# Two layers of attention, gated linear attention and routed expert MLPs

A Trainium2 kernel in raw Bass, and a series of changes to it. Each change is traced through the code, then its result is given.

For each of two layers the tensor engine runs the projections, attention, gated linear attention and router, and then passes over `PAIRS` = 8 pairs of experts. `sp` streams weights into the six-slot `ring`: dense units first, then six units per expert pair, of which units 0 to 3 hold gate and up weights and units 4 and 5 hold down weights. The first three units of pair 4 go to `more` and `mixer` instead of the ring. Within a pair PE gathers token columns through PSUM into `hg`, sums gate and up in `ps` banks 0 and 1, and applies the down weights and a scatter, while the scalar engine copies and takes sigmoids and the vector engine multiplies and adds the results. Every hand-over is ordered by semaphores; most of the expert ones are raised once to 1 before the passes and then counted per pair.

## The inputs

The reference program's inputs, by name, type and shape:

~~~text
x_prompt: float32 [1, 128, 1024]
x_sample: float32 [1, 128, 1024]
cache_k: float32 [1, 2, 128, 2, 64]
cache_v: float32 [1, 2, 128, 2, 64]
state_gla: float32 [1, 2, 2, 4, 64, 128]
c: float32 [1, 1024]
c_ctx: float32 [1024]
norm1: float32 [2, 1024]
norm2: float32 [2, 1024]
w_ada: float32 [2, 1024, 6144]
b_ada: float32 [2, 6144]
w_in: float32 [2, 1024, 4384]
q_norm: float32 [2, 64]
k_norm: float32 [2, 64]
gla_w2: float32 [2, 2, 16, 256]
gla_b: float32 [2, 2, 256]
gla_norm: float32 [2, 128]
w_pa: float32 [2, 512, 1024]
w_pb: float32 [2, 512, 1024]
w_out: float32 [2, 1024, 1024]
router_w: float32 [1024, 16]
router_bias: float32 [16]
w_gate: float32 [2, 16, 1024, 512]
w_up: float32 [2, 16, 1024, 512]
w_down: float32 [2, 16, 512, 1024]
~~~

## The kernel

This version passes the check below. Parts that the changes do not touch are left out, as marked.

~~~python
from contextlib import ExitStack
import numpy as np
import concourse.bass as bass
from concourse import mybir
F32 = mybir.dt.float32
I32 = mybir.dt.int32
ALU = mybir.AluOpType
ACT = mybir.ActivationFunctionType
AX = mybir.AxisListType.X
P = 128
T = 128
S = 2
NT = S * T
LAYERS = 2
D = 1024
KT = D // P
HD = 64
HEADS = 8
KVH = 2
G = HEADS // KVH
ROPE_THETA = 10000.0
GRID_W = 64
GH = 4
DK = 64
DV = 128
RANK = 16
NE = 16
NG = 4
EPG = NE // NG
FE = 512
FT = FE // P
EPS = 1e-6
NEG = -3.0e38
Q0, K0, V0, GQ0, GK0, GV0, GG0, LR0, GA0, GB0 = 0, 512, 640, 768, 1024, 1280, 1792, 2304, 2336, 3360
IN_W = 4384
EXP_LN = "natural_log_exp_and_others"
RSQ = 5
SQUARES = 2 + KT
TMW = LR0
IN_UNITS = [(0, 512), (512, 512), (1024, 512), (1536, 512), (2048, 288)]
GATE_UNITS = [(GA0, 512), (GA0 + 512, 512), (GB0, 512), (GB0 + 512, 512)]
RING = 6
UNIT = 4096
ADA = 12
SLOTS = 64
PAIRS = NE // 2
MORE_PAIR = 4
MORE = (0, 1, 2)
LEVELS = 7
LV_COLS = LEVELS * T
KE_DVE = 2
D_W = LV_COLS + 2 * T
CONSTS = [("ident", P), ("ones", P), ("before", P), ("slot", SLOTS), ("cos", HD), ("sin", HD), ("order_g", NG),
          ("order_e", NE), ("dec_f", D_W), ("dec_b", D_W), ("mask", LV_COLS + T)]
PARAMS = [("cond", KT * S), ("b_ada", LAYERS * 48), ("norm1", LAYERS * KT), ("norm2", LAYERS * KT),
          ("bias_r", NE), ("w_r", KT * 32)]
LPARAMS = [("state", GH * DV), ("ck", P), ("cv", P), ("w2", 2 * GH * DK), ("qn", HD), ("kn", HD), ("gln", DV)]
def offsets(parts):
    at, out = 0, {}
    for name, n in parts:
        out[name] = (at, n)
        at += n
    return out, at
CO, CW = offsets(CONSTS)
C_LATE = CO["dec_f"][0]
PO, PW = offsets(PARAMS)
LO, LW = offsets(LPARAMS)
HOLE = ("none", 0)
def fill_list(l):
    gates = [("gate", c) for c in range(8)]
    ada = [("ada", a) for a in range(ADA)]
    pa = [("pa", m) for m in range(4)]
    if l + 1 < LAYERS:
        return gates + [ada[4], HOLE, pa[0], HOLE, pa[1], HOLE, ada[5], HOLE, pa[2], HOLE, pa[3], ada[6], ada[7], ada[8],
                        ada[9], ada[10], ada[11]]
    return gates + [HOLE, HOLE, ada[6], HOLE, pa[0], HOLE, pa[1], HOLE, pa[2], HOLE, pa[3], HOLE, ada[7], HOLE, ada[8],
                    ada[9]]
def early_units(l):
    return [4, 5] if l else []
def window(l):
    return [(l + 1, a) for a in range(4)] if l + 1 < LAYERS else [(l, ADA - 2), (l, ADA - 1)]
def ada_before_experts(l):
    return ADA * (l + 1) if l + 1 < LAYERS else ADA * (l + 1) - 2
EARLY = 1
def dense_order():
    out = [(0, "ada", a) for a in range(4)]
    for l in range(LAYERS):
        out += [(l, "ada", a) for a in early_units(l)]
        out += [(l, "in", n) for n in range(len(IN_UNITS))]
        for kind, n in fill_list(l):
            if kind == "ada" or (kind, n) == ("pa", 0):
                out.append((l, kind, n))
            elif kind == "gate" and n % 2 == 0:
                out.append((l, "gates", n // 2))
        out += [(l, "pb", 0), (l, "out", 0), (l, "out", 1)]
        out += [(ll, "ada", a) for ll, a in window(l)]
    return out
ORDER = dense_order()
PLACE = {key: n for n, key in enumerate(ORDER)}
BEFORE = [PLACE[(w[0], "ada", w[1])] + 1 for w in (window(l)[-1] for l in range(LAYERS))]
def build(nc, xT, consts, params, lparams, w_ada, w_in, w_pa, w_pb, w_out, w_gate, w_up, w_down,
          yT, new_k, new_v, new_state):
    ctx = ExitStack()
    with ctx:
        def sb(name, shape, dt=F32):
            return ctx.enter_context(nc.sbuf_tensor(name, shape, dt))
        def sem(name):
            return ctx.enter_context(nc.semaphore(name))
# ... lines 109 to 129 left out
        ps = ctx.enter_context(nc.psum_tensor("ps", [P, 8, 512], F32))
# ... lines 131 to 140 left out
        def C(name):
            at, n = CO[name]
            return cst[:, at:at + n]
        def PR(name):
            at, n = PO[name]
            return par[:, at:at + n]
        def LP(name):
            at, n = LO[name]
            return lpar[:, at:at + n]
        ident, ones = C("ident"), C("ones")
        BIG_RMS = (rs[:, :], qk2[:, 0, :, :].rearrange("p a t -> p (a t)"), qk2[:, 1, :, :].rearrange("p a t -> p (a t)"))
        QK_RMS = (sm[:, 32:52], sm[:, 64:84], sm[:, 84:104])
        GLA_RMS = (sm[:, 52:56], sm[:, 104:108], sm[:, 108:112])
# ... lines 154 to 157 left out
        tmf = tm[:, :, :].rearrange("p s n -> p (s n)")
        hg = tmf[:, 0:1024].rearrange("p (k n) -> p k n", k=KT)
        yy = tmf[:, 1024:2048]
        eg = tmf[:, 2048:2560].rearrange("p (a n) -> p a n", a=2)
# ... lines 162 to 171 left out
        in_x, in_c, in_d, in_p, in_lp = sem("in_x"), sem("in_c"), sem("in_d"), sem("in_p"), sem("in_lp")
        dense_full = [sem(f"dense_full{u}") for u in range(RING)]
        m_silu, m_shift = [[sem(f"{n}{l}") for l in range(LAYERS)] for n in ("m_silu", "m_shift")]
        moe_full = [[sem(f"moe_full{l}_{u}") for u in range(RING)] for l in range(LAYERS)]
        more_full = [[sem(f"more_full{l}_{u}") for u in MORE] for l in range(LAYERS)]
        cond_exp, cs_ready, zeroed = sem("cond_exp"), sem("cs_ready"), sem("zeroed")
        ada_rows, ada_copied, ada_cols, ada_mod = sem("ada_rows"), sem("ada_copied"), sem("ada_cols"), sem("ada_mod")
        sq_act, sq_dve, ssum, xr_ready = sem("sq_act"), sem("sq_dve"), sem("ssum"), sem("xr_ready")
        gain_ready = sem("gain_ready")
        var_ready, rsq_ready = sem("var_ready"), sem("rsq_ready")
        h_dve, h_act = sem("h_dve"), sem("h_act")
        proj, proj_copied, proj_lr, lr_copied = sem("proj"), sem("proj_copied"), sem("proj_lr"), sem("lr_copied")
        la_mm, la_min, la_ln, la_ready = sem("la_mm"), sem("la_min"), sem("la_ln"), sem("la_ready")
        gg_exp, gg_ready = sem("gg_exp"), sem("gg_ready")
        k_normed, qk_ready = sem("k_normed"), sem("qk_ready")
        att_t, att_copied = sem("att_t"), sem("att_copied")
        scored, maxed, exped, normed = sem("scored"), sem("maxed"), sem("exped"), sem("normed")
        prob_t, prob_copied, att_o, att_o_copied = sem("prob_t"), sem("prob_copied"), sem("att_o"), sem("att_o_copied")
        gate_mm, gate_exp, gate_sig = sem("gate_mm"), sem("gate_exp"), sem("gate_sig")
        g_t, g_copied, g_dec, g_exp = sem("g_t"), sem("g_copied"), sem("g_dec"), sem("g_exp")
        g_qe, g_ke, g_lev, g_st, g_o, g_o_copied = (sem("g_qe"), sem("g_ke"), sem("g_lev"), sem("g_st"), sem("g_o"),
                                                    sem("g_o_copied"))
        g_kt, g_kt_copied, g_sf_copied = sem("g_kt"), sem("g_kt_copied"), sem("g_sf_copied")
        g_normed, g_nt, g_nt_copied = sem("g_normed"), sem("g_nt"), sem("g_nt_copied")
        pa_mm, pa_used, pb_mm, merged = sem("pa_mm"), sem("pa_used"), sem("pb_mm"), sem("merged")
        out_mm, x_mid, x_done = sem("out_mm"), sem("x_mid"), sem("x_done")
        r_rows, r_copied, r_sum = sem("r_rows"), sem("r_copied"), sem("r_sum")
        r_log, r_exp_in, h2_t, h2_copied = sem("r_log"), sem("r_exp_in"), sem("h2_t"), sem("h2_copied")
        sel_ready, pos_mm, routed = sem("sel_ready"), sem("pos_mm"), sem("routed")
        def per_layer(name):
            return [sem(f"{name}{l}") for l in range(LAYERS)]
        m_onehot, m_gather, m_hg = per_layer("m_onehot"), per_layer("m_gather"), per_layer("m_hg")
        m_gwt, m_gwt_copied, m_sig = per_layer("m_gwt"), per_layer("m_gwt_copied"), per_layer("m_sig")
        m_gu = [[sem(f"m_gu{l}_{half}") for half in range(2)] for l in range(LAYERS)]
        m_dn = [[sem(f"m_dn{l}_{half}") for half in range(2)] for l in range(LAYERS)]
        m_act, m_at, m_at_copied = per_layer("m_act"), per_layer("m_at"), per_layer("m_at_copied")
        m_dy, m_y, m_scat, m_x = per_layer("m_dy"), per_layer("m_y"), per_layer("m_scat"), per_layer("m_x")
        kv_out, st_out, y_out = sem("kv_out"), sem("st_out"), sem("y_out")
        dve_step, act_step, pool_step = sem("dve_step"), sem("act_step"), sem("pool_step")
        def unit_src(key):
            _, kind, n = key
            l = key[0]
            rows = lambda w: w.rearrange("(k p) n -> p k n", p=P)
            if kind == "ada":
                return rows(w_ada[l])[:, :, n * 512:(n + 1) * 512]
            if kind in ("in", "gates"):
                at, w = (IN_UNITS if kind == "in" else GATE_UNITS)[n]
                return rows(w_in[l])[:, :, at:at + w]
            if kind == "out":
                return rows(w_out[l])[:, :, n * 512:(n + 1) * 512]
            return rows({"pa": w_pa, "pb": w_pb}[kind][l])
        def unit(key):
            n = PLACE[key]
            kts = 4 if key[1] in ("pa", "pb") else KT
            w = IN_UNITS[key[2]][1] if key[1] == "in" else UNIT // kts
            return ring[:, n % RING, 0:kts * w].rearrange("p (k n) -> p k n", k=kts), n
        def expert_space(l, u, in_more):
            if in_more and u in MORE:
                return (more[:, 0, :], more[:, 1, :], mixer[:, NT:NT + UNIT])[u]
            return ring[:, (BEFORE[l] + u) % RING, :]
        def gu_unit(l, half, e, in_more):
            return expert_space(l, 2 * half + e, in_more).rearrange("p (j k n) -> p j k n", j=2, k=KT)
        def down_unit(l, half):
            return expert_space(l, 4 + half, False).rearrange("p (e k n) -> p e k n", e=2, k=FT // 2)
        def used(n):
            l, kind, i = ORDER[n]
            return {"ada": (ada_rows, ADA * l + i + 1),
                    "in": (proj, 10 * l + 2 * i + 2),
                    "gates": (gate_mm, 8 * l + 2 * i + 2),
                    "pa": (pa_mm, 4 * l + 4), "pb": (pb_mm, 4 * l + 4), "out": (out_mm, KT * l + 4 * i + 4)}[kind]
        block = ctx.enter_context(nc.Block())
        @block.sync
        def _(sp):
            sp.dma_start(par[:, :], params).then_inc(in_p, 16)
            sp.dma_start(x[:, :, :], xT).then_inc(in_x, 16)
            sp.dma_start(cst[:, 0:C_LATE], consts[:, 0:C_LATE]).then_inc(in_c, 16)
            def expert_unit(l, pr, u, full, in_more=False):
                for j in range(2):
                    if u < 4:
                        hh, e = u // 2, u % 2
                        src = (w_gate, w_up)[j][l, bass.ds(pr * 2 + e, 1)].rearrange("o (k p) n -> p (o k) n", p=P)
                        src, dst = src[:, :, hh * 256:(hh + 1) * 256], gu_unit(l, hh, e, in_more)[:, j]
                    else:
                        src = w_down[l, bass.ds(pr * 2 + j, 1)].rearrange("o (k p) n -> p (o k) n", p=P)
                        src, dst = src[:, 2 * (u - 4):2 * (u - 4) + 2, :], down_unit(l, u - 4)[:, j]
                    sp.dma_start(dst, src).then_inc(full, 16)
            def pair(l, pr, waits, first=0):
                for u in range(first, RING):
                    sp.wait_ge(*waits[u])
                    expert_unit(l, pr, u, moe_full[l][u])
            def more_unit(l, u):
                expert_unit(l, MORE_PAIR, u, more_full[l][u], True)
            def expert_use(l, q):
                return [(m_gu[l][0], q + 1)] * 2 + [(m_gu[l][1], q + 1)] * 2 + [(m_dn[l][0], q + 1), (m_dn[l][1], q + 1)]
            def pass_end(l, q):
                m = len(MORE)
                pair(l, MORE_PAIR, expert_use(l, q + MORE_PAIR), m)
                pair(l, MORE_PAIR + 1, expert_use(l, q + MORE_PAIR)[:m] + expert_use(l, q + MORE_PAIR + 1)[m:])
                with sp.Fori(MORE_PAIR + 2, PAIRS) as pr:
                    pair(l, pr, expert_use(l, q + pr))
            n = 0
            for l in range(LAYERS):
                while n < BEFORE[l]:
                    dst, _ = unit(ORDER[n])
                    if n >= RING:
                        sp.wait_ge(*used(n - RING))
                    if l and n - BEFORE[l - 1] < RING:
                        sp.wait_ge(*expert_use(l - 1, passes * PAIRS)[n - BEFORE[l - 1]])
                    sp.dma_start(dst, unit_src(ORDER[n])).then_inc(dense_full[n % RING], 16)
                    n += 1
                    if n == RING:
                        sp.dma_start(cst[:, C_LATE:CW], consts[:, C_LATE:CW]).then_inc(in_d, 16)
                sp.wait_ge(merged, 4 * (l + 1))
                more_unit(l, 0)
                more_unit(l, 2)
                pair(l, 0, [used(n - RING + u) for u in range(RING)])
                sp.wait_ge(h2_t, 4 * (l + 1))
                more_unit(l, 1)
                with sp.Fori(1, MORE_PAIR) as pr:
                    pair(l, pr, expert_use(l, pr))
                pass_end(l, 0)
                sp.wait_ge(routed, l + 1)
                passes = sp.snap(sp.value_load(npass[0:1, l:l + 1], min_val=1, max_val=4))
                with sp.If(passes - 1):
                    with sp.Fori(1, passes) as pss:
                        sp.wait_ge(m_gu[l][1], pss * PAIRS)
                        for u in MORE:
                            more_unit(l, u)
# ... lines 300 to 308 left out
        def _(pe):
            def full(*key):
                w, n = unit(key)
                pe.wait_ge(dense_full[n % RING], 16 * (n // RING + 1))
                return w
            def ada_a(l, a):
                w = full(l, "ada", a)
                if l or a:
                    pe.wait_ge(ada_copied, l * ADA + a)
                for k in range(KT):
                    j = 32 * (k % 4)
                    mm = pe.matmul(ps[j:j + 32, 7, :], cs[:, k, :], w[:, k, :], start=k < 4, stop=k >= 4)
                mm.then_inc(ada_rows, 1)
            def ada_b(l, a):
                pe.wait_ge(ada_copied, l * ADA + a + 1)
                if l or a:
                    pe.wait_ge(ada_mod, l * ADA + a)
                for i in range(4):
                    mm = pe.transpose(ps[:, 6, i * P:(i + 1) * P], adarow[:, i * P:(i + 1) * P], ident)
                mm.then_inc(ada_cols, 1)
# ... lines 329 to 351 left out
            def flush():
                while late:
                    ada_b(*late.pop())
# ... lines 355 to 365 left out
            def norm_sum(k0, k1):
                for k in range(k0, k1):
                    mm = pe.matmul(ps[:, 0, 0:NT], ones, h[:, k, :], start=k == 0, stop=k == KT - 1)
                if k1 == KT:
                    mm.then_inc(ssum, 1)
            def norm_sum_mid(l, k):
                pe.wait_ge(sq_act, SQUARES * l + 3 + k)
                norm_sum(k, k + 1)
# ... lines 374 to 376 left out
            for l in range(LAYERS):
# ... lines 378 to 469 left out
                def gla_in(i):
                    s, hh = i // GH, i % GH
                    n = 8 * l + i
                    if i:
# ... lines 474 to 476 left out
                    for j, at in enumerate((GQ0, GK0)):
                        for d in range(2):
                            mm = pe.matmul(ps[d * DK:(d + 1) * DK, 4, j * T:(j + 1) * T],
                                           tm[:, s, at + hh * DK:at + (hh + 1) * DK], ident, start=True, stop=True)
                    mm.then_inc(g_t, 1)
                    if i:
                        pe.wait_ge(g_exp, n)
                    last = ((512, 512, 0),) if s == 0 else ((512, 384, 0), (LV_COLS + T, T, 384))
                    for half, parts in enumerate((((0, 512, 0),), last)):
                        for at, w, to in parts:
                            for d, dec in enumerate((C("dec_f"), C("dec_b"))):
                                mm = pe.matmul(ps[d * DK:(d + 1) * DK, half, to:to + w],
                                               la[:, s, d * GH * DK + hh * DK:d * GH * DK + (hh + 1) * DK],
                                               dec[:, at:at + w], start=True, stop=True)
                    mm.then_inc(g_dec, 1)
# ... lines 492 to 503 left out
                def gla_keys(i):
                    pe.wait_ge(g_copied, 8 * l + i + 2)
                    pe.transpose(ps[:, 4, 384:512], kst[:, :], ident).then_inc(g_kt, 1)
                def gla_out(i):
                    s, hh = i // GH, i % GH
                    n = 8 * l + i
                    pe.wait_ge(g_st, n + 1)
# ... lines 511 to 513 left out
                    if s == 0:
                        pe.wait_ge(g_kt_copied, 4 * l + i + 1)
                    val = tm[:, s, GV0 + hh * DV:GV0 + (hh + 1) * DV]
                    mm = pe.matmul(ps[:, 4, 256:384], st[:, :], val, start=True, stop=s == 0)
                    if s:
                        mm = pe.matmul(ps[:, 4, 256:384], qin[:, :], LP("state")[:, hh * DV:(hh + 1) * DV],
                                       start=False, stop=True)
                    else:
# ... lines 522 to 553 left out
                for b in range(KT):
# ... lines 555 to 557 left out
                    for k in range(KT):
                        if b == 0 and k % 2 == 0:
                            pe.wait_ge(merged, 4 * l + k // 2 + 1)
                        mm = pe.matmul(ps[:, 4 + b % 4, (b // 4) * NT:(b // 4 + 1) * NT], w[:, k, (b % 4) * P:(b % 4 + 1) * P],
# ... lines 562 to 574 left out
                    j = 32 * (k % 4)
                    mm = pe.matmul(ps[j:j + 32, 1, 0:NT], PR("w_r")[:, k * 32:(k + 1) * 32], h[:, k, :],
                                   start=k < 4, stop=k >= 4)
                mm.then_inc(r_rows, 1)
                for b in range(4):
                    for j in range(4):
                        s, k = (4 * b + j) // KT, (4 * b + j) % KT
                        mm = pe.transpose(ps[:, 2 + b, j * P:(j + 1) * P], h[:, k, s * T:(s + 1) * T], ident)
                    mm.then_inc(h2_t, 1)
                    if b == 0:
                        pe.wait_ge(r_copied, l + 1)
                        for s in range(S):
                            mm = pe.transpose(ps[:, 1, NT + s * T:NT + (s + 1) * T], rrow[:, s * T:(s + 1) * T], ident)
                        mm.then_inc(r_log, 1)
                ada_b(*win[1])
                for w in win[2:3]:
                    ada_a(*w)
                pe.wait_ge(sel_ready, l + 1)
                sel = rt[:, 0, :, :]
                for s in range(S):
                    if s:
                        pe.matmul(ps[:, 1, 64 + NE:64 + 2 * NE], ones, sel[:, 0, :], start=True, stop=False)
                    pe.matmul(ps[:, 1, 64 + s * NE:64 + (s + 1) * NE], C("before"), sel[:, s, :], start=s == 0, stop=True)
                for s in range(S):
                    mm = pe.matmul(ps[:, 1, 128:128 + NE], ones, sel[:, s, :], start=s == 0, stop=s == 1)
                mm.then_inc(pos_mm, 1)
                if win[2:]:
                    ada_b(*win[2])
                    ada_a(*win[3])
                    ada_b(*win[3])
                pe.wait_ge(h2_copied, 4 * (l + 1))
                pe.wait_ge(routed, l + 1)
                passes = pe.snap(pe.value_load(npass[0:1, l:l + 1], min_val=1, max_val=4))
                for s_ in (m_gather[l], m_gwt[l], *m_gu[l], m_at[l], *m_dn[l], m_scat[l]):
                    pe.sem_inc(s_, 1)
                pe.wait_ge(ada_mod, ada_before_experts(l) + len(win))
                def gather(pss, pr, b):
                    if b == 0:
                        pe.wait_ge(m_onehot[l], pss * PAIRS + pr + 2)
                    for j in range(4):
                        for s in range(S):
                            k = 4 * b + j
                            mm = pe.matmul(ps[:, 4 + b, j * P:(j + 1) * P], h2tok[:, s, k * P:(k + 1) * P], gg[:, s, :],
                                           start=s == 0, stop=s == 1)
                    mm.then_inc(m_gather[l], 1)
                def turn_gates(q):
                    pe.wait_ge(m_gwt_copied[l], q + 1)
                    for s in range(S):
                        mm = pe.transpose(ps[:, 7, s * P:(s + 1) * P], gw[:, s, :], ident)
                    mm.then_inc(m_gwt[l], 1)
                def expert_pair(pss, pr, in_more=False, later=False, last=False):
                    q = pss * PAIRS + pr
                    for half in range(2):
                        pe.wait_ge(m_act[l], q * 2 + 1)
                        for e in range(2):
                            u = 2 * half + e
                            if u not in MORE:
                                pe.wait_ge(moe_full[l][u], q * 32 + 32)
                            elif in_more:
                                pe.wait_ge(more_full[l][u], pss * 32 + 32)
                            else:
                                loads = pr if later else pr + 1
                                pe.wait_ge(moe_full[l][u], pss * (32 * (PAIRS - 1)) + loads * 32)
                        for k in range(KT):
                            if half == 0 and k in (0, 4):
                                pe.wait_ge(m_hg[l], q * 2 + 2 + k // 4)
                            for e in range(2):
                                r = e * SLOTS
                                mm = pe.matmul(ps[r:r + SLOTS, half, :].rearrange("p (j n) -> p j n", j=2), hg[:, k, r:r + SLOTS],
                                               gu_unit(l, half, e, in_more)[:, :, k, :], start=k == 0, stop=k == KT - 1)
                        mm.then_inc(m_gu[l][half], 1)
                    pe.wait_ge(m_x[l], q * 4 + 1)
                    pe.wait_ge(m_y[l], q * 2 + 1)
                    def down(k, n):
                        for e in range(2):
                            r = e * SLOTS
                            mm = pe.matmul(ps[r:r + SLOTS, 2 + n, :], at_[:, k, r:r + SLOTS],
                                           down_unit(l, k // 2)[:, e, k % 2, n * 512:(n + 1) * 512],
                                           start=k == 0, stop=k == FT - 1)
                        return mm
                    for half in range(2):
                        pe.wait_ge(m_act[l], q * 2 + 2 + half)
                        pe.wait_ge(m_at_copied[l], q * 2 + 1 + half)
                        for j in range(2):
                            mm = pe.transpose(ps[:, 6, (2 * half + j) * P:(2 * half + j + 1) * P],
                                              aa[:, half, j * P:(j + 1) * P], ident)
                        mm.then_inc(m_at[l], 1)
                        if not last:
                            gather(pss, pr + 1, half)
                        pe.wait_ge(m_at_copied[l], q * 2 + 2 + half)
                        pe.wait_ge(moe_full[l][4 + half], q * 32 + 32)
                        if half == 0:
                            for k in range(2):
                                for n in range(2):
                                    mm = down(k, n)
                            mm.then_inc(m_dn[l][0], 1)
                        else:
                            for n in range(2):
                                down(2, n)
                                down(3, n).then_inc((m_dy[l], m_dn[l][1])[n], 1)
                    if not last:
                        turn_gates(q + 1)
                        pe.wait_ge(m_hg[l], q * 2 + 5)
                    pe.wait_ge(m_gwt_copied[l], q + 2)
                    for f in range(4):
# ... lines 680 to 683 left out
                        for j in range(2):
                            k = 2 * f + j
                            mm = pe.matmul(ps[:, 4 + f % 2, j * NT:(j + 1) * NT], yy[:, k * P:(k + 1) * P], gwt,
                                           start=True, stop=True)
                        mm.then_inc(m_scat[l], 1)
                with pe.Fori(0, passes) as pss:
                    pe.wait_ge(m_x[l], pss * (PAIRS * 4) + 1)
# ... lines 691 to 693 left out
                    with pe.Fori(0, MORE_PAIR) as pr:
                        expert_pair(pss, pr)
                    expert_pair(pss, MORE_PAIR, in_more=True)
                    with pe.Fori(MORE_PAIR + 1, PAIRS - 1) as pr:
                        expert_pair(pss, pr, later=True)
                    expert_pair(pss, PAIRS - 1, later=True, last=True)
        @block.scalar
        def _(act):
            steps = [0]
            def link(ins):
                steps[0] += 1
                ins.then_inc(act_step, 1)
                act.wait_ge(act_step, steps[0])
            def copy(out, in_, scale=1.0):
                return act.activation(out, in_, ACT.Copy, scale=scale)
            def inv_root(work, step):
                act.wait_ge(var_ready, step)
                link(act.activation(work[1], work[0], ACT.Ln))
                act.activation(work[1], work[1], ACT.Exp, scale=-0.5).then_inc(rsq_ready, 1)
            def squares(k0, k1):
                act.activation(h[:, k0:k1, :], x[:, k0:k1, :], ACT.Square).then_inc(sq_act, 1)
# ... lines 715 to 724 left out
            def ada_copy(l, a):
                act.wait_ge(ada_rows, l * ADA + a + 1)
                if l or a:
                    act.wait_ge(ada_cols, l * ADA + a)
                copy(adarow[:, :], ps[:, 7, :]).then_inc(ada_copied, 1)
            def gate_copy(l, c):
                act.wait_ge(gate_mm, 8 * l + c + 1)
                if c == 0:
                    act.wait_ge(la_ready, 2 * l + 2)
                if c == 4:
                    act.wait_ge(gg_ready, l + 1)
                to = (sga if c < 4 else sgb)[:, 2 * (c % 4):2 * (c % 4) + 2, :]
                copy(to, ps[:, 5, :].rearrange("p (a n) -> p a n", a=2)).then_inc(gate_exp, 1)
            def gate_sigmoids(l):
                act.wait_ge(gate_exp, 8 * (l + 1))
                act.activation(sga[:, :, :], sga[:, :, :], ACT.Sigmoid)
                act.activation(sgb[:, :, :], sgb[:, :, :], ACT.Sigmoid).then_inc(gate_sig, 1)
                act.preload_act_table_set(EXP_LN)
            fills = []
            def fill(l):
                if fills:
                    kind, n = fills.pop(0)
                    if kind == "ada":
                        ada_copy(l, n)
                    elif kind == "gate":
                        gate_copy(l, n)
                    elif kind == "pa" and n == 0:
                        gate_sigmoids(l)
            act.preload_act_table_set(EXP_LN)
# ... lines 754 to 756 left out
            for l in range(LAYERS):
# ... lines 758 to 832 left out
                def gla_kt(i):
                    if i < GH:
                        m = 4 * l + i
                        act.wait_ge(g_kt, m + 1)
                        if i:
                            act.wait_ge(g_o, 8 * l + i)
                        copy(lrt[:, 0:T], ps[:, 4, 384:512]).then_inc(g_kt_copied, 1)
                def gla_out(i):
                    s, hh = i // GH, i % GH
                    n = 8 * l + i
                    act.wait_ge(g_o, n + 1)
                    if s == 0:
                        if l and i == 0:
                            act.wait_ge(st_out, 16 * l)
                        copy(sfin[:, hh, :], ps[:, 4, 384:512]).then_inc(g_sf_copied, 1)
                    copy(tm[:, s, hh * DV:(hh + 1) * DV], ps[:, 4, 256:384]).then_inc(g_o_copied, 1)
                act.wait_ge(prob_t, 4 * (l + 1))
                act.wait_ge(att_o, 4 * (l + 1))
# ... lines 851 to 877 left out
                act.wait_ge(r_sum, l + 1)
                act.activation(rt[:, 1, :, :], rt[:, 1, :, :], ACT.Exp, scale=-1.0).then_inc(r_exp_in, 1)
                for b in range(4):
                    act.wait_ge(h2_t, 4 * l + b + 1)
                    copy(sgb[:, 2 * b:2 * b + 2, :], ps[:, 2 + b, :].rearrange("p (a n) -> p a n", a=2)).then_inc(h2_copied, 1)
                for w in window(l)[2:]:
                    ada_copy(*w)
                act.wait_ge(kv_out, 32 * (l + 1))
                act.wait_ge(routed, l + 1)
                passes = act.snap(act.value_load(npass[0:1, l:l + 1], min_val=1, max_val=4))
                for s_ in (m_hg, m_gwt_copied, m_sig, m_at_copied, m_y):
                    act.sem_inc(s_[l], 1)
                act.preload_act_table(ACT.Sigmoid)
                def gathered(q, b):
                    act.wait_ge(m_gather[l], q * 2 + 2 + b)
                    if b == 0:
                        act.wait_ge(m_gu[l][1], q + 1)
                    copy(hg[:, 4 * b:4 * b + 4, :], ps[:, 4 + b, :].rearrange("p (a n) -> p a n", a=4)).then_inc(m_hg[l], 1)
                def turned_gates(q):
                    act.wait_ge(m_gwt[l], q + 2)
                    act.wait_ge(m_scat[l], q * 4 + 1)
                    copy(gwt, ps[:, 7, 0:NT]).then_inc(m_gwt_copied[l], 1)
                def expert_pair(q, last):
                    for half in range(2):
                        act.wait_ge(m_gu[l][half], q + 2)
                        act.wait_ge(m_act[l], q * 2 + 1)
                        act.activation(eg[:, half, :], ps[:, half, 0:256], ACT.Sigmoid).then_inc(m_sig[l], 1)
                    for half in range(2):
                        act.wait_ge(m_at[l], q * 2 + 2 + half)
                        act.wait_ge(m_dn[l][half], q + 1)
                        copy(at_[:, 2 * half:2 * half + 2, :],
                             ps[:, 6, half * 256:(half + 1) * 256].rearrange("p (a n) -> p a n", a=2)
                             ).then_inc(m_at_copied[l], 1)
                        if not last:
                            gathered(q + 1, half)
                    for n in range(2):
                        act.wait_ge(*((m_dy[l], q + 1), (m_dn[l][1], q + 2))[n])
                        copy(yy[:, n * 512:(n + 1) * 512], ps[:, 2 + n, :]).then_inc(m_y[l], 1)
                    if not last:
                        turned_gates(q + 1)
                with act.Fori(0, passes) as pss:
                    for b in range(2):
                        gathered(pss * PAIRS, b)
                    turned_gates(pss * PAIRS)
                    with act.Fori(0, PAIRS - 1) as pr:
                        expert_pair(pss * PAIRS + pr, False)
                    expert_pair(pss * PAIRS + (PAIRS - 1), True)
        @block.vector
        def _(dve):
            steps = [0]
            def link(ins):
                steps[0] += 1
                ins.then_inc(dve_step, 1)
                dve.wait_ge(dve_step, steps[0])
            def rows(ap, shape):
                return ap.unsqueeze(1).to_broadcast(shape)
            def each(ap, shape):
                return ap.unsqueeze(len(shape) - 1).to_broadcast(shape)
            def inv_rms(work, n, src, step):
                v, y, t = work
                dve.tensor_scalar(v, src, 1.0 / n, EPS, ALU.mult, ALU.add).then_inc(var_ready, 1)
                dve.wait_ge(rsq_ready, step)
                link(dve.tensor_tensor(t, y, y, ALU.mult))
                link(dve.scalar_tensor_tensor(t, t, -0.5, v, ALU.mult, ALU.mult))
                link(dve.scalar_tensor_tensor(v, t, 1.5, y, ALU.add, ALU.mult))
            def one_over_one_plus(ap):
                link(dve.tensor_scalar(ap, ap, 1.0, None, ALU.add))
                link(dve.reciprocal(ap, ap))
            def squares():
                dve.tensor_tensor(h[:, 6:KT, :], x[:, 6:KT, :], x[:, 6:KT, :], ALU.mult).then_inc(sq_dve, 1)
            def gains(l, n):
                dve.wait_ge(ada_mod, l * ADA + (4 if n == 0 else 10))
                norm = PR("norm1" if n == 0 else "norm2")[:, l * KT:(l + 1) * KT]
                c = mod[:, l, 24 * n + 8:24 * n + 16, :]
                link(dve.tensor_scalar(modA[:, n, :, :], c, 1.0, None, ALU.add))
                dve.tensor_tensor(modA[:, n, :, :], modA[:, n, :, :], each(norm, [P, KT, S]),
                                  ALU.mult).then_inc(gain_ready, 1)
                dve.wait_ge(gain_ready, 2 * l + n + 1)
            def norm_sum(l, n):
                if l or n:
                    gains(l, n)
                dve.wait_ge(ssum, 2 * l + n + 1)
                inv_rms(BIG_RMS, D, ps[:, 0, 0:NT], RSQ * l + (1 if n == 0 else 5))
                for k in (4, 0, 6, 2):
                    dve.tensor_tensor(h[:, k:k + 2, :], x[:, k:k + 2, :], rows(rs[:, :], [P, 2, NT]),
                                      ALU.mult).then_inc(xr_ready, 1)
            def norm_mod(l, n):
                if not (l or n):
                    gains(l, n)
                dve.wait_ge(xr_ready, 4 * (2 * l + n + 1))
                for k in range(4):
                    for s in range(S):
                        c = slice(s * T, (s + 1) * T)
                        ins = dve.tensor_scalar(h[:, k, c], h[:, k, c], modA[:, n, k, s:s + 1],
                                                mod[:, l, 24 * n + k, s:s + 1], ALU.mult, ALU.add)
                    ins.then_inc(h_dve, 1)
            def ada_bias(l, a):
                dve.wait_ge(ada_cols, l * ADA + a + 1)
                b = PR("b_ada")[:, l * 48 + 4 * a:l * 48 + 4 * a + 4]
                m = mod[:, l, 4 * a:4 * a + 4, :]
                parts = ps[:, 6, :].rearrange("p (a q n) -> p a n q", a=4, q=4)[:, :, 0:S, :]
                link(dve.tensor_reduce(m, parts, AX, ALU.add))
                dve.tensor_tensor(m, m, each(b, [P, 4, S]), ALU.add).then_inc(ada_mod, 1)
            def merge_a(l, m):
                dve.wait_ge(gate_sig, l + 1)
                dve.wait_ge(pa_mm, 4 * l + m + 1)
                a = sga[:, 2 * m:2 * m + 2, :]
                dve.tensor_tensor(a, a, ps[:, 5, :].rearrange("p (a n) -> p a n", a=2), ALU.mult).then_inc(pa_used, 1)
            fills, late = [], []
            def fill(l):
                while late:
                    ada_bias(*late.pop())
                if fills:
                    kind, n = fills.pop(0)
                    if kind == "ada":
                        late.append((l, n))
                    elif kind == "pa":
                        merge_a(l, n)
# ... lines 996 to 1003 left out
            for l in range(LAYERS):
# ... lines 1005 to 1163 left out
                def first_max(vals, flags, n, order):
                    link(dve.tensor_reduce(sm[:, 8:10], vals, AX, ALU.max))
                    link(dve.tensor_tensor(flags, vals, each(sm[:, 8:10], [P, S, n]), ALU.is_equal))
                    link(dve.tensor_tensor(flags, flags, rows(order, [P, S, n]), ALU.mult))
                    link(dve.tensor_reduce(sm[:, 8:10], flags, AX, ALU.max))
                    link(dve.tensor_tensor(flags, flags, each(sm[:, 8:10], [P, S, n]), ALU.is_equal))
# ... lines 1170 to 1183 left out
                for j in range(3):
                    ins = dve.tensor_scalar(sm[:, 9 + j:10 + j], sm[:, 8:9], float(SLOTS * (j + 1)), None, ALU.is_gt)
                link(ins)
                link(dve.tensor_reduce(sm[:, 12:13], sm[:, 9:12], AX, ALU.add))
# ... lines 1188 to 1197 left out
                dve.wait_ge(ada_mod, ada_before_experts(l) + len(window(l)))
                for s_ in (m_onehot, m_act, m_x):
                    dve.sem_inc(s_[l], 1)
                def onehots(pr, gathered):
                    if gathered is not None:
                        dve.wait_ge(m_gather[l], gathered * 2 + 1)
                        dve.wait_ge(m_gwt[l], gathered + 1)
                    for s in range(S):
                        for e in range(2):
                            at = posm[:, s, bass.ds(pr * 2 + e, 1)]
                            c = slice(e * SLOTS, (e + 1) * SLOTS)
                            dve.tensor_scalar(gg[:, s, c], C("slot"), at, None, ALU.is_equal)
                            ins = dve.tensor_scalar(gw[:, s, c], C("slot"), at, gates[:, s, bass.ds(pr * 2 + e, 1)],
# ... lines 1211 to 1216 left out
                def activate(q):
                    for half in range(2):
                        dve.wait_ge(m_sig[l], q * 2 + 2 + half)
                        dve.wait_ge(m_at[l], q * 2 + 1)
                        gate, up, e = ps[:, half, 0:256], ps[:, half, 256:512], eg[:, half, :]
                        dve.tensor_tensor(e, e, gate, ALU.mult).then_inc(m_silu[l], 1)
                        dve.wait_ge(m_silu[l], q * 2 + 1 + half)
                        dve.tensor_tensor(aa[:, half, :], e, up, ALU.mult).then_inc(m_act[l], 1)
                def add_experts(q):
                    for f in range(4):
                        dve.wait_ge(m_scat[l], q * 4 + f + 2)
                        for j in range(2):
                            for s in range(S):
# ... lines 1230 to 1234 left out
                with dve.Fori(0, passes) as pss:
                    with dve.Fori(0, PAIRS - 1) as pr:
# ... lines 1237 to 1239 left out
                        add_experts(q)
                    dve.tensor_scalar(posm, posm, -float(SLOTS), None, ALU.add).then_inc(m_shift[l], 1)
                    dve.wait_ge(m_shift[l], pss + 1)
                    onehots(0, pss * PAIRS + PAIRS)
# ... lines 1244 to 1285 left out
        def part(ap):
            v = ap.rearrange("p (b c n) -> p b c n", c=2, n=half)
            return v[:, :, right, :]
# ... lines 1289 to 1291 left out
def shape_constants():
    c = np.zeros((P, CW), np.float32)
    def put(name, v):
        at, n = CO[name]
        c[:, at:at + n] = v
# ... lines 1297 to 1311 left out
    put("before", u < t)
    put("slot", np.arange(1, SLOTS + 1)[None])
    inv = (np.float32(ROPE_THETA) ** (-np.arange(0, HD // 2, 2, dtype=np.float32) / np.float32(HD // 2))).astype(np.float32)
    row = (np.arange(T) // int(GRID_W)).astype(np.float32)[:, None] * inv
# ... lines 1316 to 1321 left out
def kernel(**inputs):
# ... lines 1323 to 1325 left out
    L = LAYERS
    def chan(v):
        v = v.reshape(v.shape[:-1] + (v.shape[-1] // P, P))
        return np.moveaxis(v, -1, 0)
# ... lines 1330 to 1341 left out
        def put(name, v, rows=P):
            at, n = LO[name]
            lparams[l, 0:rows, at:at + n] = v
# ... lines 1345 to 1361 left out
    args = [nc.dram_tensor(n, v.shape, F32, kind="ExternalInput").ap() for n, v in arrays.items()]
    args += [nc.dram_tensor(n, s, F32, kind="ExternalOutput").ap() for n, s in outs]
# ... lines 1364 to 1370 left out
~~~

## The check

Each version is built for the chip and then run in the instruction-level simulator with its race detector on. The run must end, and the outputs must be finite and agree with the reference within bounds. A version can fail by a data race (a PSUM bank conflict among them), a semaphore race, a deadlock, NaN or inf, wrong values, a read of memory that it has not written, or a refusal by the build. The simulator fills memory that was never written with NaN and refuses most reads of bytes that still belong to an earlier tile.

## Change 1, to the kernel above

~~~diff
--- before.py
+++ after.py
@@ -14,6 +14,7 @@
 LAYERS = 2
 D = 1024
 KT = D // P
+KH = KT // 2
 HD = 64
 HEADS = 8
 KVH = 2
@@ -202,6 +203,7 @@
             return [sem(f"{name}{l}") for l in range(LAYERS)]
         m_onehot, m_gather, m_hg = per_layer("m_onehot"), per_layer("m_gather"), per_layer("m_hg")
         m_gwt, m_gwt_copied, m_sig = per_layer("m_gwt"), per_layer("m_gwt_copied"), per_layer("m_sig")
+        m_rows = per_layer("m_rows")
         m_gu = [[sem(f"m_gu{l}_{half}") for half in range(2)] for l in range(LAYERS)]
         m_dn = [[sem(f"m_dn{l}_{half}") for half in range(2)] for l in range(LAYERS)]
         m_act, m_at, m_at_copied = per_layer("m_act"), per_layer("m_at"), per_layer("m_at_copied")
@@ -229,8 +231,8 @@
             if in_more and u in MORE:
                 return (more[:, 0, :], more[:, 1, :], mixer[:, NT:NT + UNIT])[u]
             return ring[:, (BEFORE[l] + u) % RING, :]
-        def gu_unit(l, half, e, in_more):
-            return expert_space(l, 2 * half + e, in_more).rearrange("p (j k n) -> p j k n", j=2, k=KT)
+        def gu_unit(l, kh, e, in_more):
+            return expert_space(l, 2 * kh + e, in_more).rearrange("p (j k n) -> p j k n", j=2, k=KH)
         def down_unit(l, half):
             return expert_space(l, 4 + half, False).rearrange("p (e k n) -> p e k n", e=2, k=FT // 2)
         def used(n):
@@ -248,9 +250,9 @@
             def expert_unit(l, pr, u, full, in_more=False):
                 for j in range(2):
                     if u < 4:
-                        hh, e = u // 2, u % 2
+                        kh, e = u // 2, u % 2
                         src = (w_gate, w_up)[j][l, bass.ds(pr * 2 + e, 1)].rearrange("o (k p) n -> p (o k) n", p=P)
-                        src, dst = src[:, :, hh * 256:(hh + 1) * 256], gu_unit(l, hh, e, in_more)[:, j]
+                        src, dst = src[:, kh * KH:(kh + 1) * KH, :], gu_unit(l, kh, e, in_more)[:, j]
                     else:
                         src = w_down[l, bass.ds(pr * 2 + j, 1)].rearrange("o (k p) n -> p (o k) n", p=P)
                         src, dst = src[:, 2 * (u - 4):2 * (u - 4) + 2, :], down_unit(l, u - 4)[:, j]
@@ -605,7 +607,7 @@
                 pe.wait_ge(h2_copied, 4 * (l + 1))
                 pe.wait_ge(routed, l + 1)
                 passes = pe.snap(pe.value_load(npass[0:1, l:l + 1], min_val=1, max_val=4))
-                for s_ in (m_gather[l], m_gwt[l], *m_gu[l], m_at[l], *m_dn[l], m_scat[l]):
+                for s_ in (m_gather[l], m_gwt[l], m_rows[l], *m_gu[l], m_at[l], *m_dn[l], m_scat[l]):
                     pe.sem_inc(s_, 1)
                 pe.wait_ge(ada_mod, ada_before_experts(l) + len(win))
                 def gather(pss, pr, b):
@@ -624,10 +626,10 @@
                     mm.then_inc(m_gwt[l], 1)
                 def expert_pair(pss, pr, in_more=False, later=False, last=False):
                     q = pss * PAIRS + pr
-                    for half in range(2):
-                        pe.wait_ge(m_act[l], q * 2 + 1)
+                    pe.wait_ge(m_act[l], q * 2 + 1)
+                    for kh in range(2):
                         for e in range(2):
-                            u = 2 * half + e
+                            u = 2 * kh + e
                             if u not in MORE:
                                 pe.wait_ge(moe_full[l][u], q * 32 + 32)
                             elif in_more:
@@ -635,14 +637,20 @@
                             else:
                                 loads = pr if later else pr + 1
                                 pe.wait_ge(moe_full[l][u], pss * (32 * (PAIRS - 1)) + loads * 32)
-                        for k in range(KT):
-                            if half == 0 and k in (0, 4):
-                                pe.wait_ge(m_hg[l], q * 2 + 2 + k // 4)
-                            for e in range(2):
-                                r = e * SLOTS
-                                mm = pe.matmul(ps[r:r + SLOTS, half, :].rearrange("p (j n) -> p j n", j=2), hg[:, k, r:r + SLOTS],
-                                               gu_unit(l, half, e, in_more)[:, :, k, :], start=k == 0, stop=k == KT - 1)
-                        mm.then_inc(m_gu[l][half], 1)
+                        pe.wait_ge(m_hg[l], q * 2 + 2 + kh)
+                        for half in range(2):
+                            for kk in range(KH):
+                                k = kh * KH + kk
+                                for e in range(2):
+                                    r = e * SLOTS
+                                    mm = pe.matmul(ps[r:r + SLOTS, half, :].rearrange("p (j n) -> p j n", j=2),
+                                                   hg[:, k, r:r + SLOTS],
+                                                   gu_unit(l, kh, e, in_more)[:, :, kk, half * 256:(half + 1) * 256],
+                                                   start=k == 0, stop=k == KT - 1)
+                            if kh:
+                                mm.then_inc(m_gu[l][half], 1)
+                        if kh == 0:
+                            mm.then_inc(m_rows[l], 1)
                     pe.wait_ge(m_x[l], q * 4 + 1)
                     pe.wait_ge(m_y[l], q * 2 + 1)
                     def down(k, n):
~~~

The change splits the gate and up weight units by row blocks instead of columns, reorders the matmuls in `expert_pair` to match, and adds the semaphore `m_rows`. Two things are to be checked: whether the sums in `ps` banks 0 and 1 survive being accumulated in two interleaved parts, and whether the `m_gu` counts in `expert_use` still imply that a unit's last read has finished.

`ps[r:r + SLOTS, half, :]` puts half 0 in bank 0 and half 1 in bank 1. The order is k 0 to 3 into bank 0, then bank 1, then k 4 to 7 into bank 0, then bank 1. `start` is true only at k = 0. By the Trainium skill's "PSUM — Partial Sum Buffer" it clears written-bits only in the output's bank and quadrants; the experts own partitions 0–63 and 64–127. Bank 1's start thus leaves bank 0's partial sum accumulating. ACT and DVE read behind `m_gu`, raised within a pair only at k = 7, and the next pair waits for `m_act` at `q * 2 + 1`. Load and matmul share the 4 by 512 view, and the `m_hg` waits precede their halves of `hg`.

Units 0 and 1 are read only in `kh` 0. `m_gu[l][0]` is raised in `kh` 1, and matmuls complete in program order (the Trainium skill, "TensorE: Matmul & The Clock Gate"), so it covers those reads. `m_gu[l][1]` rides on the last matmul reading units 2 and 3. Both start at 1 and gain 1 per pair, so `q + 1` means q pairs are done. Nothing waits on `m_rows`.

Verdict: it passes the check.

Result: the version passed the check.

## Change 2, on top of change 1

~~~diff
--- before.py
+++ after.py
@@ -264,7 +264,7 @@
             def more_unit(l, u):
                 expert_unit(l, MORE_PAIR, u, more_full[l][u], True)
             def expert_use(l, q):
-                return [(m_gu[l][0], q + 1)] * 2 + [(m_gu[l][1], q + 1)] * 2 + [(m_dn[l][0], q + 1), (m_dn[l][1], q + 1)]
+                return [(m_rows[l], q + 1)] * 2 + [(m_gu[l][1], q + 1)] * 2 + [(m_dn[l][0], q + 1), (m_dn[l][1], q + 1)]
             def pass_end(l, q):
                 m = len(MORE)
                 pair(l, MORE_PAIR, expert_use(l, q + MORE_PAIR), m)
~~~

The change makes the reloads of expert units 0 and 1 wait on `m_rows[l]` instead of `m_gu[l][0]`. Two things are to be checked: whether the `m_rows[l]` increment comes only after the last matmul that reads units 0 and 1 of the pair, and whether its count matches `q + 1` in every use of `expert_use`, across pairs, passes and the next layer's dense loads.

`mm.then_inc(m_rows[l], 1)` follows the `half` loop under `if kh == 0`, so it rides on the matmul of half 1, kk 3, e 1. Units 0 and 1 are `2 * kh + e` at `kh` 0, and their readers are the 16 matmuls of that step, this one last. Matmuls complete in program order (the Trainium skill, "TensorE: Matmul & The Clock Gate"), so the increment follows all 16 reads. The units are the moving operand; an early weight load touches only `hg`.

PE gives `m_rows[l]` 1 by `sem_inc` and 1 per pair, so `q + 1` means q pairs have read these units. In the first pass pairs 1 to 3 ask for `pr` + 1, which pair `pr` − 1 supplies. Pair 5 asks for q + 5, covering pairs 0 to 3; pair 4 reads `more`, not these ring slots. Pairs 6 and 7 ask for q + 7 and q + 8.

A pass runs 4 + 1 + 2 + 1 = 8 pairs, matching `PAIRS`. The final count 1 + 8·passes equals what `expert_use(l - 1, passes * PAIRS)` asks for before dense loads reuse the slots.

Verdict: it passes the check.

Result: the version passed the check.

## Change 3, on top of change 2

~~~diff
--- before.py
+++ after.py
@@ -250,9 +250,9 @@
             def expert_unit(l, pr, u, full, in_more=False):
                 for j in range(2):
                     if u < 4:
-                        kh, e = u // 2, u % 2
+                        hh, e = u // 2, u % 2
                         src = (w_gate, w_up)[j][l, bass.ds(pr * 2 + e, 1)].rearrange("o (k p) n -> p (o k) n", p=P)
-                        src, dst = src[:, kh * KH:(kh + 1) * KH, :], gu_unit(l, kh, e, in_more)[:, j]
+                        src, dst = src[:, :, hh * 256:(hh + 1) * 256], gu_unit(l, hh, e, in_more)[:, j]
                     else:
                         src = w_down[l, bass.ds(pr * 2 + j, 1)].rearrange("o (k p) n -> p (o k) n", p=P)
                         src, dst = src[:, 2 * (u - 4):2 * (u - 4) + 2, :], down_unit(l, u - 4)[:, j]
~~~

The change makes `expert_unit` fetch all row blocks of `w_gate` and `w_up` at half width per unit, where it fetched half the row blocks at full width. Two things are to be checked: whether the matmuls in `expert_pair` find each row block and column range where the load put it, and whether both sides of each `dma_start` agree in shape under the `gu_unit` view.

`expert_pair` reads `gu_unit(l, kh, e, in_more)[:, :, kk, half * 256:(half + 1) * 256]` against `hg[:, k, r:r + SLOTS]` with k = 4·kh + kk, meaning row block k, columns from 256·half. The load now puts source block b, columns from 256·hh, into the unit of `hh` in order, 256 elements per block, while a row of the unit holds 512. Block b thus lands in row b // 2, columns from 256·(b % 2). The matmul finds block 2·kk + half, columns from 256·kh. At kh 0, half 0, kk 1 it multiplies gathered block 1 by weight block 2. Of 16 combinations only (kh, half, kk) = (0, 0, 0) and (1, 1, 3) agree.

As for shape, the source is 128 by 8 by 256 and the `gu_unit` side, with `k=KH`, is 128 by 4 by 512. Both have 2048 elements per partition, so the space is filled completely and each `dma_start` adds its 16.

All waits are met and every value is finite, but the sums in `ps` banks 0 and 1 are wrong. They spoil `yT`, and layer 0's error enters layer 1's `new_k`, `new_v` and `new_state`.

Verdict: it gives wrong values.

Result: the version gave wrong values.

~~~text
output 0 (1, 128, 1024): relative error 2.979e-01 (under 2e-2 is asked for); farthest at (0, 77, 728): -0.18842172622680664 for 2.580934762954712
output 1 (1, 128, 1024): relative error 3.738e-01 (under 2e-2 is asked for); farthest at (0, 100, 659): 3.1807515621185303 for -7.229609966278076
output 2 (1, 2, 128, 2, 64): relative error 1.393e-01 (under 2e-2 is asked for); farthest at (0, 1, 40, 0, 57): 0.19723831117153168 for 2.642103433609009
output 3 (1, 2, 128, 2, 64): relative error 1.367e-01 (under 2e-2 is asked for); farthest at (0, 1, 111, 0, 22): 1.4034126996994019 for 0.5735845565795898
output 4 (1, 2, 2, 4, 64, 128): relative error 1.708e-01 (under 2e-2 is asked for); farthest at (0, 1, 1, 0, 54, 55): 6.9072184562683105 for 12.595004081726074
~~~
